# Hybrid attention-convolution block followed by a conformer convolution and SwiGLU block

A Trainium2 kernel in Tile, and a series of changes to it. Each change is traced through the code, then its result is given.

The kernel streams weights by DMA into `raw` tiles. ScalarE and VectorE or GpSimd split each half into `hi` and `lo` tiles, and `gemm`, `gemm_t`, `conv_block` or `finish` multiplies them on TensorE with activations that are split the same way. Eight PSUM banks are shared by three tags: `acc` with four slots for products, and `tp` and `aux` with two slots each for transposes, broadcasts and scratch. `Act.pending` and `later` place the preparation of the next operand between matmuls, so that chunks are normalised, transposed and stored shortly before they are read. `build` runs attention and gated convolution, a squared-ReLU MLP, the embedding gate, a 31-tap convolution with layer norm, and a SwiGLU stage whose `finish` writes the output. Tile derives the dependencies from tile accesses, and a tile's slot returns when all its accessors are done.

## The inputs

The reference program's inputs, by name, type and shape:

~~~text
x: float32 [1, 256, 2048]
p: float32 [1, 1, 256, 256]
g_mix: float32 [1, 2048]
w_in: float32 [1, 2048, 10240]
g_q: float32 [1, 128]
g_k: float32 [1, 128]
w_conv: float32 [1, 3, 1024]
w_attn_out: float32 [1, 1024, 2048]
w_conv_out: float32 [1, 1024, 2048]
w_o: float32 [1, 2048, 2048]
g_mlp: float32 [1, 2048]
w_up: float32 [1, 2048, 8192]
w_down: float32 [1, 8192, 2048]
g_ple: float32 [1, 2048]
w_ple_gate: float32 [1, 2048, 2048]
w_ple_proj: float32 [1, 256, 2048]
meta_tokens_2: float32 [16, 2048]
rel_bias_2: float32 [32, 32]
conv_w_in_2: float32 [1, 2048, 4096]
conv_b_in_2: float32 [1, 4096]
conv_w_dw_2: float32 [1, 31, 2048]
conv_b_dw_2: float32 [1, 2048]
conv_ln_g_2: float32 [1, 2048]
conv_ln_b_2: float32 [1, 2048]
conv_w_out_2: float32 [1, 2048, 2048]
conv_b_out_2: float32 [1, 2048]
attn_w_qkv_2: float32 [0, 2048, 2560]
attn_b_qkv_2: float32 [0, 2560]
attn_sinks_2: float32 [0, 32]
attn_w_o_2: float32 [0, 2048, 2048]
attn_b_o_2: float32 [0, 2048]
norm_mix_pre_2: float32 [1, 2048]
norm_mix_post_2: float32 [1, 2048]
norm_ffn_pre_2: float32 [1, 2048]
norm_ffn_post_2: float32 [1, 2048]
ffn_w_gate_2: float32 [1, 2048, 5632]
ffn_w_up_2: float32 [1, 2048, 5632]
ffn_w_down_2: float32 [1, 5632, 2048]
~~~

## The kernel

This version passes the check below.

~~~python
from contextlib import ExitStack
import numpy as np
import concourse.bass as bass
import concourse.tile as tile
from concourse import mybir
from concourse.masks import make_identity
F32 = mybir.dt.float32
F32R = mybir.dt.float32r
BF16 = mybir.dt.bfloat16
AF = mybir.ActivationFunctionType
ALU = mybir.AluOpType
AX = mybir.AxisListType
PSUM = bass.MemoryType.PSUM
P = 128
S = 256
D = 2048
KT = D // P
C = 512
NC4 = D // C
META = 16
SM = S + META
NH = 8
FF1 = 8192
FF2 = 5632
RMS_EPS = 1e-6
LN_EPS = 1e-5
TAPS = 31
PAD = TAPS - 1 - META
BIG = 3.0e38
ROWS = {}
def _rows():
    at = 0
    for name, n in (
        ("g_mix", 16), ("g_mlp", 16), ("g_ple", 16), ("g_pre", 16), ("ln_g", 16), ("ln_b", 16),
        ("g_fpre", 16), ("b_in", 32), ("b_dw", 16), ("g_q", 1), ("g_k", 1), ("w_conv", 24),
        ("w_dw", TAPS * 16),
    ):
        ROWS[name] = at
        at += n
    return at
NROWS = _rows()
NTAB = -(-NROWS // P)
W_CG_CHUNKS = [8, 9, 10, 11, 6, 7, 12, 13, 14, 15, 16, 17, 18, 19]
FF2_GROUPS = [(0, 8), (8, 8), (16, 6)]
CW = 256
POOL_TAPS, POOL_TAPS_LAST, PE_TAPS_LAST, LATE_TAPS = 4, 7, 16, 8
class Act(list):
    def __init__(self, tiles):
        super().__init__(tiles)
        self.pending = []
        self.ahead = 2
    def need(self, k):
        while self.pending and self.pending[0][0] <= k + self.ahead:
            self.pending.pop(0)[1]()
class Kernel:
    RAW, HL, LEAD = 3, 5, 3
    def __init__(self, ctx, tc, a):
        self.tc, self.nc, self.a = tc, tc.nc, a
        pool = lambda name, bufs, **kw: ctx.enter_context(tc.tile_pool(name=name, bufs=bufs, **kw))
        self.const = pool("const", 1)
        self.rawp = pool("raw", self.RAW)
        self.hlp = pool("hl", self.HL)
        self.actp = pool("act", 4)
        self.m8p = pool("m8", 4)
        self.t2p = pool("t2", 4)
        self.smp = pool("sm", 2)
        self.accp = pool("acc", 4, space=PSUM)
        self.tpp = pool("tp", 2, space=PSUM)
        self.auxp = pool("aux", 2, space=PSUM)
        self.units = []
        self.n_loaded = self.n_split = self.n_taken = 0
        self.raws, self.parts, self.halves = {}, {}, []
        self.todo = []
        self.limit = 1 << 30
        self.lead = self.LEAD
        self.pool_lo = set()
    def plan(self, ap, half_units=2, pool_lo=False):
        u = len(self.units)
        self.units.append((ap, half_units))
        for i in range(half_units):
            if pool_lo:
                self.pool_lo.add(len(self.halves))
            self.halves.append((u, i))
    def plan_pair(self, ap0, ap1, pool_lo=(False, False)):
        at = len(self.halves)
        self.plan(ap0, pool_lo=pool_lo[0])
        self.plan(ap1, pool_lo=pool_lo[1])
        h, on = self.halves[at:], [at + i in self.pool_lo for i in range(4)]
        self.halves[at:] = [h[0], h[2], h[1], h[3]]
        self.pool_lo -= set(range(at, at + 4))
        self.pool_lo |= {at + i for i, j in enumerate((0, 2, 1, 3)) if on[j]}
    def load(self):
        u = self.n_loaded
        if u >= len(self.units):
            return
        ap, n = self.units[u]
        raw = self.rawp.tile([P, 2 * 1024], F32, name=f"raw{u}", tag="raw")
        self.raws[u] = raw
        self.nc.sync.dma_start(raw[:, :n * 1024], ap)
        self.n_loaded += 1
    def split(self):
        i = self.n_split
        if i >= len(self.halves):
            return
        u, j = self.halves[i]
        while self.n_loaded <= u:
            self.load()
        raw = self.raws[u][:, j * 1024:(j + 1) * 1024]
        hi = self.hlp.tile([P, 1024], F32R, name=f"hi{i}", tag="hi")
        lo = self.hlp.tile([P, 1024], F32R, name=f"lo{i}", tag="lo")
        self.nc.scalar.activation(hi, raw, AF.Copy)
        eng = self.nc.gpsimd if i in self.pool_lo else self.nc.vector
        eng.tensor_tensor(lo, raw, hi.bitcast(F32), op=ALU.subtract)
        self.parts[i] = (hi, lo)
        self.n_split += 1
        if self.n_split < len(self.halves):
            while self.n_loaded < min(len(self.units), min(u for u, _ in self.halves[self.n_split:self.n_split + 3]) + self.RAW):
                self.load()
    def take(self):
        i = self.n_taken
        while self.n_split <= min(i + self.lead, self.limit - 1, len(self.halves) - 1):
            self.split()
        self.n_taken += 1
        due = [f for n, f in self.todo if n <= i]
        self.todo = [(n, f) for n, f in self.todo if n > i]
        for f in due:
            f()
        return self.parts.pop(i)
    def fill(self):
        while self.n_split < min(self.n_taken + self.LEAD, len(self.halves)):
            self.split()
    def later(self, n, f):
        self.todo.append((self.n_taken + n - 1, f))
    def flush(self):
        while self.todo:
            todo, self.todo = self.todo, []
            for _, f in todo:
                f()
    def small(self, tag, n=8, bufs=None):
        return self.smp.tile([P, n], F32, name=tag, tag=tag, **({"bufs": bufs} if bufs else {}))
    def t2(self, name):
        return self.t2p.tile([P, C], F32, name=name, tag="t2")
    def rows(self, name, i, n=1):
        at = ROWS[name] + i
        return self.tab[:, at:at + n]
    def sumsq(self, x, out, parts=P):
        junk = self.smp.tile([P, C], BF16, name="junk", tag="junk", bufs=1)
        self.nc.scalar.activation(junk[:parts, :x.shape[-1]], x, AF.Square, accum_out=out)
    def rstd(self, sums, out, power=-0.5, count=D, eps=RMS_EPS):
        parts, n = out.shape[0], out.shape[1]
        v = self.small("rs_v")[:parts]
        if sums.shape[-1] > n:
            self.nc.vector.reduce_sum(v[:, :n], sums, axis=AX.X)
            sums = v[:, :n]
        self.nc.vector.tensor_scalar(v[:, :n], sums, 1.0 / count, eps, op0=ALU.mult, op1=ALU.add)
        e = self.mhalf if power == -0.5 else self.mone
        self.nc.gpsimd.tensor_tensor(out, v[:, :n], e[:parts, :n], op=ALU.pow)
    def new_act(self, name, halves=2):
        return Act([self.actp.tile([P, 8, 2, SM], F32R, name=f"{name}{i}", tag="act") for i in range(halves)])
    def put(self, act, kt, off, src, n=1, scale=None, width=S):
        t = act[kt // 8]
        k = kt % 8
        hi = t[:, k:k + n, 0, off:off + width]
        lo = t[:, k:k + n, 1, off:off + width]
        if n == 1:
            hi, lo = t[:, k, 0, off:off + width], t[:, k, 1, off:off + width]
        if scale is None:
            self.nc.scalar.activation(hi, src, AF.Copy)
            self.nc.vector.tensor_tensor(lo, src, hi.bitcast(F32), op=ALU.subtract)
        else:
            self.nc.scalar.activation(hi, src, AF.Copy, scale=scale)
            self.nc.vector.scalar_tensor_tensor(lo, src, scale, hi.bitcast(F32), op0=ALU.mult, op1=ALU.subtract)
    def turn(self, srcs, act, kt0, gain, off=0):
        tps = []
        for jj in range(2):
            tp = self.tpp.tile([P, 2, S], F32, name="tp", tag="tp")
            for j in range(2):
                for h in range(2):
                    k = 2 * jj + j
                    self.nc.tensor.transpose(tp[:, j, h * P:(h + 1) * P], srcs[h][:, k * P:(k + 1) * P], self.ident)
            tps.append(tp)
        for j in range(2):
            for jj in range(2):
                k = kt0 + 2 * jj + j
                self.put(act, k, off, tps[jj][:, j, :], scale=self.rows(gain, k))
    def acc(self, name="acc"):
        return [self.accp.tile([P, C], F32, name=f"{name}{h}", tag="acc") for h in range(2)]
    def gemm(self, act, k0, nk, *outs, last=True):
        mm = self.nc.tensor.matmul
        for kk in range(0, nk, 2):
            for out in outs:
                act.need(k0 + kk)
                hi, lo = self.take()
                for j in range(2):
                    k = k0 + kk + j
                    act.need(k)
                    t, kq = act[k // 8], k % 8
                    st, en = kk + j == 0, last and kk + j == nk - 1
                    w_hi, w_lo = hi[:, j * C:(j + 1) * C], lo[:, j * C:(j + 1) * C]
                    for h in range(2):
                        s = slice(h * P, (h + 1) * P)
                        mm(out[h], t[:, kq, 0, s], w_hi, start=st, stop=False)
                        mm(out[h], t[:, kq, 0, s], w_lo, start=False, stop=False)
                        mm(out[h], t[:, kq, 1, s], w_hi, start=False, stop=en)
    def gemm_t(self, act, nk, n=1):
        mm = self.nc.tensor.matmul
        outs = [[self.accp.tile([P, 2, S], F32, name=f"acct{b}", tag="acc") for b in range(2)] for _ in range(n)]
        for kk in range(0, nk, 4):
            for out in outs:
                act.need(kk)
                hi, lo = self.take()
                for j in range(4):
                    k = kk + j
                    act.need(k)
                    x = act[k // 8][:, k % 8, :, :S]
                    for b in range(2):
                        c = slice(j * CW + b * P, j * CW + (b + 1) * P)
                        if k == 0:
                            mm(out[b], hi[:, c], x, start=True, stop=False)
                            mm(out[b][:, 0], lo[:, c], x[:, 0], start=False, stop=False)
                        else:
                            mm(out[b][:, 0], lo[:, c], x[:, 0], start=False, stop=False)
                            mm(out[b], hi[:, c], x, start=False, stop=k == nk - 1)
        ts = []
        for out in outs:
            t = self.t2("gt").rearrange("p (b s) -> p b s", b=2)
            for b in range(2):
                self.nc.scalar.activation(t[:, b], out[b][:, 1], AF.Copy)
            for b in range(2):
                self.nc.vector.tensor_tensor(t[:, b], out[b][:, 0], t[:, b], op=ALU.add)
            ts.append(t)
        return ts if n > 1 else ts[0]
    def bcast(self, rows):
        out = self.auxp.tile([P, len(rows), S], F32, name="bc", tag="aux")
        n = len(rows)
        for h in range(2):
            dg = self.smp.tile([P, 384], F32, name="dg", tag="w", bufs=5)
            for i, r in enumerate(rows):
                self.nc.vector.tensor_scalar(dg[:, i * P:(i + 1) * P], self.ident, r[:, h:h + 1], None, op0=ALU.mult)
            self.nc.tensor.matmul(out[:, :, h * P:(h + 1) * P], self.ones,
                                  dg[:, :n * P].rearrange("p (a b) -> p a b", a=n), start=True, stop=True)
        return out
    def over2(self, row):
        return row.unsqueeze(1).to_broadcast([P, 2, S])
    def setup(self):
        nc, a = self.nc, self.a
        warm = self.small("warm")
        nc.gpsimd.memset(warm, 0.0)
        nc.scalar.activation(warm, warm, AF.Copy)
        self.res = self.const.tile([P, 2, D], F32, name="res")
        x = a["x"].rearrange("(h p) d -> p h d", p=P)
        self.tab = self.const.tile([P, NTAB * P], F32, name="tab")
        raw = self.m8p.tile([P, 2064], F32, name="tab_raw", tag="m8")
        full = NROWS // P
        nc.scalar.dma_start(raw[:, :P], a["table"][:P, :])
        for n in range(NC4):
            nc.sync.dma_start(self.res[:, :, n * C:(n + 1) * C], x[:, :, n * C:(n + 1) * C])
            u, i = divmod(n, 2)
            if i == 0:
                self.raws[u] = self.rawp.tile([P, 2 * 1024], F32, name=f"raw{u}", tag="raw")
                self.n_loaded += 1
            c = slice(i * 1024, (i + 1) * 1024)
            nc.sync.dma_start(self.raws[u][:, c], self.units[u][0][:, c])
        nc.scalar.dma_start(raw[:, P:full * P].rearrange("p (i c) -> p i c", c=P),
                            a["table"][P:full * P, :].rearrange("(i p) c -> p i c", p=P))
        n = NROWS - full * P
        if n:
            nc.scalar.dma_start(raw[:n, full * P:(full + 1) * P], a["table"][full * P:, :])
        self.tab_raw = raw
        self.load()
        self.ident = self.const.tile([P, P], F32, name="ident")
        make_identity(nc, self.ident)
        self.ones = self.const.tile([P, P], F32, name="ones")
        nc.gpsimd.memset(self.ones, 1.0)
        self.mhalf = self.const.tile([P, 8], F32, name="mhalf")
        nc.gpsimd.memset(self.mhalf, -0.5)
        self.mone = self.const.tile([P, 8], F32, name="mone")
        nc.gpsimd.memset(self.mone, -1.0)
        self.mask = self.const.tile([P, P], F32, name="mask")
        nc.gpsimd.memset(self.mask, BIG)
        nc.gpsimd.affine_select(self.mask, self.mask, pattern=[[-1, P]], compare_op=ALU.is_ge, fill=-BIG, base=0,
                                channel_multiplier=1)
    def table(self, first, last):
        nc = self.nc
        tp = self.auxp.tile([P, C], F32, name="tp", tag="aux")
        for i in range(first, last):
            n = min(P, NROWS - i * P)
            nc.tensor.transpose(tp[:, (i - first) * P:(i - first) * P + n], self.tab_raw[:n, i * P:(i + 1) * P],
                                self.ident[:n, :n])
        w = min(last * P, NROWS) - first * P
        nc.vector.tensor_copy(self.tab[:, first * P:first * P + w], tp[:, :w])
    def chunk(self, t, n):
        return [t[:, h, n * C:(n + 1) * C] for h in range(2)]
    def stats(self, n, tag="stat"):
        if n == 0:
            self.stat = self.smp.tile([P, 2, NC4], F32, name=tag, tag="stat")
        for h in range(2):
            self.sumsq(self.res[:, h, n * C:(n + 1) * C], self.stat[:, h, n:n + 1])
    def row_scale(self, name, power=-0.5):
        r = self.const.tile([P, 2], F32, name=name)
        self.rstd(self.stat, r, power)
        return r
    def project_in(self):
        nc = self.nc
        xT = self.new_act("xT")
        r1 = self.const.tile([P, 2], F32, name="r1")
        self.lead = 1
        self.table(0, 1)
        self.split()
        def part(n):
            self.turn(self.chunk(self.res, n), xT, 4 * n, "g_mix")
            if n == 0:
                for i in range(1, NTAB, 4):
                    self.later(2, lambda i=i: self.table(i, min(i + 4, NTAB)))
            self.later(2, lambda: self.stats(n))
            if n == NC4 - 1:
                self.later(2, lambda: self.rstd(self.stat, r1))
                self.lead = self.LEAD
        xT.pending = [(4 * n, lambda n=n: part(n)) for n in range(NC4)]
        qk = self.actp.tile([P, 2, NH, S], F32, name="qk", tag="act")
        for i in range(4):
            ps = self.acc()
            self.gemm(xT, 0, KT, ps)
            if i == 0:
                g = self.rows("g_q", 0)
                nc.vector.tensor_scalar(g, g, float(P) ** -0.5, None, op0=ALU.mult)
            self.qk_norm(ps, r1, qk[:, i // 2], 4 * (i % 2), "g_q" if i < 2 else "g_k")
        v = self.m8p.tile([P, 2, 1024], F32, name="v", tag="m8")
        for i in range(2):
            ps = self.acc()
            self.gemm(xT, 0, KT, ps)
            for h in range(2):
                nc.scalar.activation(v[:, h, i * C:(i + 1) * C], ps[h], AF.Copy, scale=r1[:, h:h + 1])
        self.oT = self.new_act("oT", 1)
        for h in range(NH):
            self.later(1 + 3 * h, lambda h=h: self.attend(h, qk, v))
        bc = self.bcast([r1])
        r1b = self.smp.tile([P, S], F32, name="r1b", tag="bc", bufs=2)
        nc.vector.tensor_copy(r1b, bc[:, 0])
        r1s = self.smp.tile([P, S], F32, name="r1s", tag="bc", bufs=2)
        nc.vector.tensor_tensor(r1s, r1b, r1b, op=ALU.mult)
        cc = self.m8p.tile([P, 8, S], F32, name="cc", tag="m8")
        for i in range(4):
            t = self.gemm_t(xT, KT)
            nc.vector.tensor_tensor(cc[:, 2 * i:2 * i + 2], t, self.over2(r1s), op=ALU.mult)
        uT = self.m8p.tile([P, 8, S + 2], F32, name="uT", tag="m8")
        nc.gpsimd.memset(uT[:, :, 0:2], 0.0)
        cv = self.m8p.tile([P, 8, S], F32, name="cv", tag="m8")
        for i in range(4):
            t = self.gemm_t(xT, KT)
            nc.vector.tensor_tensor(uT[:, 2 * i:2 * i + 2, 2:2 + S], t, cc[:, 2 * i:2 * i + 2], op=ALU.mult)
            for k in range(3):
                for c in range(2 * i, 2 * i + 2):
                    w = self.rows("w_conv", k * 8 + c)
                    if k == 0:
                        nc.vector.tensor_scalar(cv[:, c], uT[:, c, 0:S], w, None, op0=ALU.mult)
                    else:
                        nc.vector.scalar_tensor_tensor(cv[:, c], uT[:, c, k:k + S], w, cv[:, c],
                                                       op0=ALU.mult, op1=ALU.add)
            nc.vector.tensor_tensor(cv[:, 2 * i:2 * i + 2], cv[:, 2 * i:2 * i + 2], self.over2(r1b), op=ALU.mult)
        self.yT = self.new_act("yT", 1)
        for i in range(4):
            t = self.gemm_t(xT, KT)
            nc.vector.tensor_tensor(t, t, cv[:, 2 * i:2 * i + 2], op=ALU.mult)
            self.put(self.yT, 2 * i, 0, t, n=2)
        self.sig = []
        for g in range(2):
            ts = [self.m8p.tile([P, 8, S], F32, name=f"sig{g}{h}", tag="m8") for h in range(2)]
            self.sig.append(ts)
            for i in range(8):
                t = self.gemm_t(xT, KT)
                nc.vector.tensor_tensor(t, t, self.over2(r1b), op=ALU.mult)
                j = 2 * i % 8
                nc.scalar.activation(ts[i // 4][:, j:j + 2], t, AF.Sigmoid)
    def qk_norm(self, ps, r1, dst, head0, gain):
        nc = self.nc
        fs = []
        for h in range(2):
            f = self.t2("f")
            nc.scalar.activation(f, ps[h], AF.Copy, scale=r1[:, h:h + 1])
            ss = self.small("qk_ss")
            for j in range(4):
                self.sumsq(f[:, j * P:(j + 1) * P], ss[:, j:j + 1])
            rs = self.small("qk_rs")
            self.rstd(ss[:, 0:4], rs[:, 0:4], count=P)
            nc.vector.tensor_tensor(f.rearrange("p (a b) -> p a b", a=4), f.rearrange("p (a b) -> p a b", a=4),
                                    rs[:, 0:4].unsqueeze(2).to_broadcast([P, 4, P]), op=ALU.mult)
            fs.append(f)
        def go():
            for jj in range(2):
                tp = self.tpp.tile([P, 2, S], F32, name="tp", tag="tp")
                for j in range(2):
                    for h in range(2):
                        k = 2 * jj + j
                        nc.tensor.transpose(tp[:, j, h * P:(h + 1) * P], fs[h][:, k * P:(k + 1) * P], self.ident)
                nc.scalar.activation(dst[:, head0 + 2 * jj:head0 + 2 * jj + 2, :], tp, AF.Copy, scale=self.rows(gain, 0))
        self.later(3, go)
    def attend(self, hd, qk, v):
        nc = self.nc
        q, k = qk[:, 0, hd], qk[:, 1, hd]
        sc = self.auxp.tile([P, 384], F32, name="sc", tag="aux")
        nc.tensor.matmul(sc[:, 0:128], q[:, 0:128], k[:, 0:128], start=True, stop=True)
        nc.tensor.matmul(sc[:, 128:384], q[:, 128:256], k, start=True, stop=True)
        pr = self.smp.tile([P, 384], F32, name="pr", tag="w", bufs=5)
        st = self.small("at_st")
        nc.vector.tensor_tensor(pr[:, 0:128], sc[:, 0:128], self.mask, op=ALU.min)
        nc.vector.tensor_copy(pr[:, 128:256], sc[:, 128:256])
        nc.vector.tensor_tensor(pr[:, 256:384], sc[:, 256:384], self.mask, op=ALU.min)
        for b, s in enumerate((slice(0, 128), slice(128, 384))):
            nc.vector.reduce_max(st[:, b:b + 1], pr[:, s], axis=AX.X)
        nc.vector.tensor_scalar(st[:, 2:4], st[:, 0:2], -1.0, None, op0=ALU.mult)
        for b, s in enumerate((slice(0, 128), slice(128, 384))):
            nc.scalar.activation(pr[:, s], pr[:, s], AF.Exp, bias=st[:, 2 + b:3 + b], accum_out=st[:, 4 + b:5 + b])
        nc.vector.reciprocal(st[:, 6:8], st[:, 4:6])
        for b, s in enumerate((slice(0, 128), slice(128, 384))):
            nc.vector.tensor_scalar(pr[:, s], pr[:, s], st[:, 6 + b:7 + b], None, op0=ALU.mult)
        def turn():
            tp = self.auxp.tile([P, 384], F32, name="pt", tag="aux")
            for i in range(3):
                nc.tensor.transpose(tp[:, i * P:(i + 1) * P], pr[:, i * P:(i + 1) * P], self.ident)
            pt = self.smp.tile([P, 384], F32, name="ptT", tag="w", bufs=5)
            nc.scalar.activation(pt, tp, AF.Copy)
            def out():
                o = self.auxp.tile([P, S], F32, name="o", tag="aux")
                c = slice(hd * P, (hd + 1) * P)
                nc.tensor.matmul(o, v[:, 0, c], pt[:, 0:256], start=True, stop=False)
                nc.tensor.matmul(o[:, 128:256], v[:, 1, c], pt[:, 256:384], start=False, stop=True)
                self.put(self.oT, hd, 0, o)
            self.later(1, out)
        self.later(2, turn)
    def merge(self):
        nc = self.nc
        mT = self.new_act("mT")
        for i in range(8):
            j = 2 * i % 8
            t = self.gemm_t(self.oT, 8)
            nc.vector.tensor_tensor(t, t, self.sig[0][i // 4][:, j:j + 2], op=ALU.mult)
            y = self.gemm_t(self.yT, 8)
            nc.vector.tensor_tensor(y, y, self.sig[1][i // 4][:, j:j + 2], op=ALU.mult)
            nc.vector.tensor_tensor(t, t, y, op=ALU.add)
            self.put(mT, 2 * i, 0, t, n=2)
        rT = self.new_act("rT")
        for n in range(NC4):
            ps = self.acc()
            self.gemm(mT, 0, KT, ps)
            self.residual(n, ps)
            self.later(2, lambda n=n: self.turn(self.chunk(self.res, n), rT, 4 * n, "g_mlp"))
        return rT
    def residual(self, n, ps, scale=None, stats=True):
        for h in range(2):
            r = self.res[:, h, n * C:(n + 1) * C]
            if scale is None:
                self.nc.vector.tensor_tensor(r, ps[h], r, op=ALU.add)
            else:
                self.nc.vector.scalar_tensor_tensor(r, ps[h], scale[:, h:h + 1], r, op0=ALU.mult, op1=ALU.add)
        if stats:
            self.stats(n)
    def mlp(self, rT):
        nc = self.nc
        r2 = self.row_scale("r2", -1.0)
        groups = FF1 // D
        for g in range(groups):
            fT = self.new_act("fT")
            for i in range(8):
                t = self.gemm_t(rT, KT)
                nc.vector.scalar_tensor_tensor(t, t, 0.0, t, op0=ALU.max, op1=ALU.mult)
                self.put(fT, 2 * i, 0, t, n=2)
            if g == groups - 1:
                pT = self.new_act("pT")
            for n in range(NC4):
                ps = self.acc()
                self.gemm(fT, 0, KT, ps)
                self.residual(n, ps, r2, stats=g == groups - 1)
                if g == groups - 1:
                    self.later(2, lambda n=n: self.turn(self.chunk(self.res, n), pT, 4 * n, "g_ple"))
        return pT
    def embed(self, pT):
        nc = self.nc
        r3 = self.row_scale("r3")
        pe = self.pe
        for n in range(NC4):
            ps = self.acc()
            self.gemm(pT, 0, KT, ps)
            sg = []
            for h in range(2):
                t = self.t2("sg")
                nc.scalar.activation(t, ps[h], AF.Sigmoid, scale=r3[:, h:h + 1])
                sg.append(t)
            ps = self.acc()
            self.gemm(pe, 0, 2, ps)
            for h in range(2):
                nc.vector.tensor_tensor(sg[h], ps[h], sg[h], op=ALU.mult)
                r = self.res[:, h, n * C:(n + 1) * C]
                nc.vector.tensor_tensor(r, r, sg[h], op=ALU.add)
            self.stats(n)
        r4 = self.row_scale("r4")
        hT = self.new_act("hT")
        for q in range(2):
            self.put(hT, 8 * q, 0, self.meta[:, 8 * q * META:8 * (q + 1) * META], n=8, width=META)
        def part(n):
            hs = []
            for h in range(2):
                t = self.t2("hn")
                nc.vector.tensor_scalar(t, self.res[:, h, n * C:(n + 1) * C], r4[:, h:h + 1], None, op0=ALU.mult)
                hs.append(t)
            self.turn(hs, hT, 4 * n, "g_pre", off=META)
        hT.pending = [(4 * n, lambda n=n: part(n)) for n in range(NC4)]
        return hT
    def load_ple(self):
        nc = self.nc
        raw = self.m8p.tile([P, 2, 256], F32, name="p_raw", tag="m8")
        nc.gpsimd.dma_start(raw, self.a["p"].rearrange("(h p) d -> p h d", p=P))
        self.pe = Act([self.m8p.tile([P, 2, 2, S], F32R, name="pe", tag="m8")])
        def go():
            tp = self.tpp.tile([P, 2, S], F32, name="tp", tag="tp")
            for j in range(2):
                for h in range(2):
                    nc.tensor.transpose(tp[:, j, h * P:(h + 1) * P], raw[:, h, j * P:(j + 1) * P], self.ident)
            self.put(self.pe, 0, 0, tp, n=2)
        self.later(8, go)
    def load_meta(self):
        nc = self.nc
        raw = self.m8p.tile([P, 2064], F32, name="meta_raw", tag="m8")
        m = raw[:META, :D]
        nc.gpsimd.dma_start(m, self.a["meta"])
        self.meta = self.const.tile([P, KT * META], F32, name="meta")
        def go():
            st = self.small("meta_st")
            for n in range(NC4):
                self.sumsq(m[:, n * C:(n + 1) * C], st[:META, n:n + 1], META)
            r = self.small("meta_r")
            self.rstd(st[:META, 0:4], r[:META, 0:1])
            nc.vector.tensor_scalar(m, m, r[:META, 0:1], None, op0=ALU.mult)
            def turn():
                tp = self.tpp.tile([P, KT, META], F32, name="tp", tag="tp")
                for k in range(KT):
                    nc.tensor.transpose(tp[:, k, :], m[:, k * P:(k + 1) * P], self.ident[:META, :META])
                g = self.rows("g_pre", 0, KT).unsqueeze(2).to_broadcast([P, KT, META])
                nc.vector.tensor_tensor(self.meta.rearrange("p (k m) -> p k m", k=KT), tp, g, op=ALU.mult)
            self.later(3, turn)
        self.later(8, go)
    def conv_block(self, hT):
        nc = self.nc
        mm = nc.tensor.matmul
        vs = [self.m8p.tile([P, 8, S], F32, name=f"vs{h}", tag="m8") for h in range(2)]
        self.vs = vs
        self.bo = self.broadcast_row("b_out")
        self.gp = self.broadcast_row("g_post")
        self.bst = [self.const.tile([P, 8, 6], F32, name=f"bst{h}") for h in range(2)]
        diag = self.actp.tile([P, PE_TAPS_LAST, P], F32, name="diag", tag="act")
        for blks in [(b,) for b in range(KT)]:
            pas = [[self.accp.tile([P, C], F32, name="pa", tag="acc")[:, :SM] for _ in range(2)] for _ in blks]
            if blks[0] == KT - 1:
                self.limit = self.n_taken + 4
            for k0 in range(0, KT, 4):
                for pa in pas:
                    hT.need(k0)
                    hi, lo = self.take()
                    for j in range(4):
                        k = k0 + j
                        hT.need(k)
                        t, kq = hT[k // 8], k % 8
                        for g in range(2):
                            c = slice(j * CW + g * P, j * CW + (g + 1) * P)
                            mm(pa[g], hi[:, c], t[:, kq, 0, :], start=k == 0, stop=False)
                            mm(pa[g], hi[:, c], t[:, kq, 1, :], start=False, stop=False)
                            mm(pa[g], lo[:, c], t[:, kq, 0, :], start=False, stop=k == KT - 1)
                i = 4 * (blks[0] - 2) + k0 // 4
                if 0 <= i < PE_TAPS_LAST:
                    nc.scalar.activation(diag[:, i], self.ident, AF.Copy,
                                         scale=self.rows("w_dw", (TAPS - 1 - i) * 16 + KT - 1))
            for blk, pa in zip(blks, pas):
                self.taps(blk, pa, diag)
        self.limit = 1 << 30
        self.late()
        self.flush()
        return self.layer_norm()
    def taps(self, blk, pa, diag):
        nc = self.nc
        last = blk == KT - 1
        sg = self.t2("sg")[:, :SM]
        nc.scalar.activation(sg, pa[1], AF.Sigmoid, bias=self.rows("b_in", 16 + blk))
        u = self.smp.tile([P, 384], F32, name="u31", tag="w", bufs=5)
        nc.vector.memset(u[:, :PAD], 0.0)
        nc.vector.scalar_tensor_tensor(u[:, PAD:PAD + SM], pa[0], self.rows("b_in", blk), sg, op0=ALU.add, op1=ALU.mult)
        if blk < KT - 1:
            self.split()
        if blk:
            self.late()
        out = self.vs[blk // 8][:, blk % 8]
        w = lambda t: self.rows("w_dw", t * 16 + blk)
        x = lambda t: u[:, t:t + S]
        n_pool = POOL_TAPS_LAST if last else POOL_TAPS
        end = TAPS - (PE_TAPS_LAST if last else 0)
        two, prod = self.t2("two"), self.t2("prod")
        nc.scalar.activation(two[:, :S], x(0), AF.Identity, scale=w(0), bias=self.rows("b_dw", blk))
        nc.scalar.activation(two[:, S:], x(1), AF.Copy, scale=w(1))
        if last:
            ps = self.tpp.tile([P, S], F32, name="pt", tag="tp")
            for t in range(end, TAPS):
                nc.tensor.matmul(ps, diag[:, TAPS - 1 - t], x(t), start=t == end, stop=t == TAPS - 1)
        c = [prod[:, :S], prod[:, S:]]
        for n in range(n_pool):
            if n > 1:
                c.append(self.smp.tile([P, 384], F32, name="prod", tag="w", bufs=5)[:, :S])
            nc.scalar.activation(c[n], x(2 + n), AF.Copy, scale=w(2 + n))
            if last and n:
                nc.gpsimd.tensor_tensor(c[0], c[0], c[n], op=ALU.add)
        if not last:
            def sums():
                for n in range(1, n_pool):
                    nc.gpsimd.tensor_tensor(c[0], c[0], c[n], op=ALU.add)
            self.later(1, sums)
        cs = [self.auxp.tile([P, S], F32, name=f"cs{i}", tag="aux") for i in range(2)]
        acc = [two[:, :S], two[:, S:]]
        def run(t0, t1):
            for t in range(t0, t1):
                o = out if t == end - 1 else cs[t % 2]
                nc.vector.scalar_tensor_tensor(o, x(t), w(t), acc[t % 2], op0=ALU.mult, op1=ALU.add)
                acc[t % 2] = o
        def rest():
            run(mid, end)
            nc.vector.tensor_tensor(out, acc[end % 2], out, op=ALU.add)
            nc.vector.tensor_tensor(out, out, c[0], op=ALU.add)
            if last:
                nc.vector.tensor_tensor(out, ps, out, op=ALU.add)
        mid = end if last else end - LATE_TAPS
        run(2 + n_pool, mid)
        self.late = rest
        if blk % 2 == 0:
            return
        def go():
            tp = self.tpp.tile([P, 2, 2, P], F32, name="tp", tag="tp")
            for j in range(2):
                v = self.vs[blk // 8][:, blk % 8 - 1 + j]
                for h in range(2):
                    nc.tensor.transpose(tp[:, h, j], v[:, h * P:(h + 1) * P], self.ident)
            for h in range(2):
                nc.vector.bn_stats(self.bst[h][:, blk // 2], tp[:, h].rearrange("p a b -> p (a b)"))
        self.later(7, go)
    def layer_norm(self):
        nc = self.nc
        mv = self.const.tile([P, 2, 2], F32, name="mv")
        lr = self.const.tile([P, 2], F32, name="lr")
        for h in range(2):
            nc.vector.bn_aggr(mv[:, h, :], self.bst[h])
        bm = self.bcast([mv[:, :, 0]])
        self.rstd(mv[:, :, 1], lr, count=1, eps=LN_EPS)
        self.fill()
        br = self.bcast([lr])
        sT = self.new_act("sT")
        made = {}
        pair = lambda k: self.vs[k // 8][:, k % 8:k % 8 + 2]
        def center(k, op, by):
            if k < KT:
                nc.vector.tensor_tensor(pair(k), pair(k), self.over2(by[:, 0]), op=op)
        def gate(k):
            if k < KT:
                v = pair(k)
                sg = made[k] = self.t2("sg").rearrange("p (a b) -> p a b", a=2)
                for j in range(2):
                    g, b = self.rows("ln_g", k + j), self.rows("ln_b", k + j)
                    nc.scalar.activation(sg[:, j], v[:, j], AF.Sigmoid, scale=g, bias=b)
                    nc.vector.tensor_scalar(v[:, j], v[:, j], g, b, op0=ALU.mult, op1=ALU.add)
                center(k + 2, ALU.mult, br)
                nc.vector.tensor_tensor(sg, v, sg, op=ALU.mult)
        def part(k):
            self.put(sT, k, 0, made[k], n=2)
            gate(k + 2)
            center(k + 6, ALU.subtract, bm)
        for k in (0, 2, 4):
            center(k, ALU.subtract, bm)
        center(0, ALU.mult, br)
        gate(0)
        sT.ahead = 1
        sT.pending = [(k, lambda k=k: part(k)) for k in range(0, KT, 2)]
        return sT
    def broadcast_row(self, name):
        t = self.m8p.tile([P, 2064], F32, name=name, tag="m8")
        self.nc.gpsimd.dma_start(t[:, :D], self.a[name].to_broadcast([P, D]))
        return t
    def conv_out(self, sT):
        nc = self.nc
        bo, gp = self.bo, self.gp
        us = [self.m8p.tile([P, 2064], F32, name=f"u2{h}", tag="m8") for h in range(2)]
        st = self.smp.tile([P, 2, NC4], F32, name="stat", tag="stat")
        def gain(n):
            s = slice(n * C, (n + 1) * C)
            for h in range(2):
                nc.gpsimd.tensor_tensor(us[h][:, s], us[h][:, s], gp[:, s], op=ALU.mult)
        for ns in ((0, 1), (2,), (3,)):
            pss = [self.acc() for _ in ns]
            self.gemm(sT, 0, KT, *pss)
            for n, ps in zip(ns, pss):
                s = slice(n * C, (n + 1) * C)
                for h in range(2):
                    nc.vector.tensor_tensor(us[h][:, s], ps[h], bo[:, s], op=ALU.add)
                    self.sumsq(us[h][:, s], st[:, h, n:n + 1])
                if n < NC4 - 1:
                    gain(n)
        self.stat = st
        r5 = self.row_scale("r5")
        gain(NC4 - 1)
        gT = self.new_act("gT")
        def add(n):
            if n < NC4:
                s = slice(n * C, (n + 1) * C)
                for h in range(2):
                    r = self.res[:, h, s]
                    nc.vector.scalar_tensor_tensor(r, us[h][:, s], r5[:, h:h + 1], r, op0=ALU.mult, op1=ALU.add)
        def part(n):
            add(n + 1)
            self.turn(self.chunk(self.res, n), gT, 4 * n, "g_fpre")
            self.later(1, lambda: self.stats(n))
            if n == NC4 - 1:
                self.later(1, lambda: self.rstd(self.stat, self.r6))
                self.later(3, lambda: nc.vector.tensor_copy(self.r6b, self.bcast([self.r6])[:, 0]))
        self.r6 = self.const.tile([P, 2], F32, name="r6")
        self.r6b = self.smp.tile([P, S], F32, name="r6b", tag="bc", bufs=2)
        add(0)
        gT.pending = [(4 * n, lambda n=n: part(n)) for n in range(NC4)]
        return gT
    def swiglu(self, gT):
        nc = self.nc
        r6b = self.r6b
        ys = [self.m8p.tile([P, 2064], F32, name=f"ys{h}", tag="m8") for h in range(2)]
        gf = self.broadcast_row("g_fpost")
        st = self.smp.tile([P, 2, NC4], F32, name="stat", tag="stat")
        for gi, (c0, nch) in enumerate(FF2_GROUPS):
            fT = self.new_act("fT")
            for n in range(nch):
                if gi == n == 0:
                    z, u = self.gemm_t(gT, KT, 2)
                else:
                    z, u = self.gemm_t(gT, KT), None
                nc.vector.tensor_tensor(z, z, self.over2(r6b), op=ALU.mult)
                sg = self.t2("sg").rearrange("p (a b) -> p a b", a=2)
                nc.scalar.activation(sg, z, AF.Sigmoid)
                nc.vector.tensor_tensor(z, z, sg, op=ALU.mult)
                u = u or self.gemm_t(gT, KT)
                nc.vector.tensor_tensor(u, u, self.over2(r6b), op=ALU.mult)
                nc.vector.tensor_tensor(u, u, z, op=ALU.mult)
                self.put(fT, 2 * n, 0, u, n=2)
            end = gi == len(FF2_GROUPS) - 1
            for n in range(NC4):
                if end and n == NC4 - 1:
                    break
                s = slice(n * C, (n + 1) * C)
                ps = self.acc()
                self.gemm(fT, 0, 2 * nch, ps)
                for h in range(2):
                    if gi == 0:
                        nc.scalar.activation(ys[h][:, s], ps[h], AF.Copy)
                    else:
                        nc.vector.tensor_tensor(ys[h][:, s], ps[h], ys[h][:, s], op=ALU.add)
                    if end:
                        self.sumsq(ys[h][:, s], st[:, h, n:n + 1])
                        nc.gpsimd.tensor_tensor(ys[h][:, s], ys[h][:, s], gf[:, s], op=ALU.mult)
        self.stat = st
        self.finish(fT, 2 * nch, ys, gf, st)
    def finish(self, fT, nk, ys, gf, st):
        nc = self.nc
        n = NC4 - 1
        s = slice(n * C, (n + 1) * C)
        ps = self.acc()
        split = max(0, nk - 2 * self.HL)
        self.gemm(fT, 0, split, ps, last=False)
        parts = {k: self.take() for k in range(split, nk, 2)}
        r7 = self.const.tile([P, 2], F32, name="r7")
        for h in range(2):
            for k in range(split, nk):
                hi, lo = parts[k - k % 2]
                t, kq, c = fT[k // 8], k % 8, slice(k % 2 * C, (k % 2 + 1) * C)
                x = t[:, kq, :, h * P:(h + 1) * P]
                nc.tensor.matmul(ps[h], x[:, 0], hi[:, c], start=k == 0, stop=False)
                nc.tensor.matmul(ps[h], x[:, 0], lo[:, c], start=False, stop=False)
                nc.tensor.matmul(ps[h], x[:, 1], hi[:, c], start=False, stop=k == nk - 1)
            y, yg = ys[h][:, s], self.t2("yg")
            nc.vector.tensor_tensor(y, ps[h], y, op=ALU.add)
            self.sumsq(y, st[:, h, n:n + 1])
            nc.vector.tensor_tensor(yg, y, gf[:, s], op=ALU.mult)
            self.rstd(st[:, h:h + 1], r7[:, h:h + 1])
            out = self.a["out"][h * P:(h + 1) * P, :]
            for i in range(NC4):
                q = slice(i * C, (i + 1) * C)
                r, y = self.res[:, h, q], ys[h][:, q] if i < NC4 - 1 else yg
                if i < NC4 - 1:
                    nc.vector.scalar_tensor_tensor(r, y, r7[:, h:h + 1], r, op0=ALU.mult, op1=ALU.add)
                else:
                    nc.scalar.activation(y, y, AF.Copy, scale=r7[:, h:h + 1])
                    nc.gpsimd.tensor_tensor(r, y, r, op=ALU.add)
                nc.sync.dma_start(out[:, q], r)
    def schedule_stream(self):
        a = self.a
        for n in range(6):
            for k in range(4):
                self.plan(a["w_qkv"][n, k])
        for n in range(28):
            for k in range(2):
                self.plan(a["w_cg"][n, k])
        for n in range(8):
            self.plan(a["w_attn_out"][n, 0])
            self.plan(a["w_conv_out"][n, 0])
        for n in range(NC4):
            for k in range(4):
                self.plan(a["w_o"][n, k])
        for g in range(FF1 // D):
            for n in range(8):
                for k in range(2):
                    self.plan(a["w_up"][8 * g + n, k])
            for n in range(NC4):
                for k in range(4):
                    self.plan(a["w_down"][n, 4 * g + k])
        for n in range(NC4):
            for k in range(4):
                self.plan(a["w_gate"][n, k])
            self.plan(a["w_proj"][n, 0], 1)
        for n in range(KT):
            for k in range(2):
                self.plan(a["c_in"][n, k], pool_lo=True)
        for k in range(4):
            self.plan_pair(a["c_out"][0, k], a["c_out"][1, k], (True, k == 0))
        for n in range(2, NC4):
            for k in range(4):
                self.plan(a["c_out"][n, k])
        for c0, nch in FF2_GROUPS:
            for n in range(c0, c0 + nch):
                if n == 0:
                    for k in range(2):
                        self.plan_pair(a["f_gate"][0, k], a["f_up"][0, k])
                    continue
                for w in ("f_gate", "f_up"):
                    for k in range(2):
                        self.plan(a[w][n, k])
            for n in range(NC4):
                for k in range(c0 // 2, (c0 + nch) // 2):
                    self.plan(a["f_down"][n, k])
    def build(self):
        self.schedule_stream()
        self.setup()
        self.project_in()
        rT = self.merge()
        self.load_ple()
        self.load_meta()
        pT = self.mlp(rT)
        hT = self.embed(pT)
        sT = self.conv_block(hT)
        gT = self.conv_out(sT)
        self.swiglu(gT)
def _blocks(w, rows=4, width=C):
    k, n = w.shape
    t = w.reshape(k // (P * rows), rows, P, n // width, width).transpose(3, 0, 2, 1, 4)
    return np.ascontiguousarray(t).reshape(n // width, k // (P * rows), P, rows * width)
def _layout(i):
    f = lambda name: np.asarray(i[name])
    out = {"x": f("x")[0], "p": f("p")[0, 0], "meta": f("meta_tokens_2")}
    w_in = f("w_in")[0].reshape(D, 20, C)
    out["w_qkv"] = _blocks(w_in[:, :6].reshape(D, -1))
    out["w_cg"] = _blocks(w_in[:, W_CG_CHUNKS].reshape(D, -1), 8, CW)
    for to, of, rows, width in (
        ("w_attn_out", "w_attn_out", 8, CW), ("w_conv_out", "w_conv_out", 8, CW), ("w_o", "w_o", 4, C),
        ("w_up", "w_up", 8, CW), ("w_down", "w_down", 4, C), ("w_gate", "w_ple_gate", 4, C),
        ("w_proj", "w_ple_proj", 2, C), ("c_out", "conv_w_out_2", 4, C), ("f_gate", "ffn_w_gate_2", 8, CW),
        ("f_up", "ffn_w_up_2", 8, CW), ("f_down", "ffn_w_down_2", 4, C),
    ):
        out[to] = _blocks(f(of)[0], rows, width)
    ci = f("conv_w_in_2")[0].reshape(D, 2, KT, P).transpose(0, 2, 1, 3).reshape(D, 2 * D)
    out["c_in"] = _blocks(ci, 8, CW)
    table = [f(n).reshape(-1, P) for n in (
        "g_mix", "g_mlp", "g_ple", "norm_mix_pre_2", "conv_ln_g_2", "conv_ln_b_2", "norm_ffn_pre_2", "conv_b_in_2",
        "conv_b_dw_2", "g_q", "g_k", "w_conv", "conv_w_dw_2")]
    out["table"] = np.concatenate(table)
    out["b_out"] = f("conv_b_out_2").reshape(1, D)
    out["g_post"] = f("norm_mix_post_2").reshape(1, D)
    out["g_fpost"] = f("norm_ffn_post_2").reshape(1, D)
    return {k: np.ascontiguousarray(v) for k, v in out.items()}
def kernel(**inputs):
    import concourse.bacc as bacc
    from concourse.bass_utils import run_bass_kernel_spmd
    nc = bacc.Bacc("TRN2", target_bir_lowering=False, num_devices=1)
    arrays = _layout(inputs)
    aps = {
        n: nc.dram_tensor(f"in_{n}", v.shape, mybir.dt.from_np(v.dtype), kind="ExternalInput").ap()
        for n, v in arrays.items()
    }
    aps["out"] = nc.dram_tensor("out", (S, D), F32, kind="ExternalOutput").ap()
    with tile.TileContext(nc) as tc, ExitStack() as ctx, tc.manual_schedule():
        Kernel(ctx, tc, aps).build()
    r = run_bass_kernel_spmd(nc, [{f"in_{n}": v for n, v in arrays.items()}], core_ids=[0])
    return r.results[0]["out"].reshape(1, S, D)
~~~

## The check

Each version is built for the chip and then run in the instruction-level simulator with its race detector on. The run must end, and the outputs must be finite and agree with the reference within bounds. A version can fail by a data race (a PSUM bank conflict among them), a semaphore race, a deadlock, NaN or inf, wrong values, a read of memory that it has not written, or a refusal by the build. The simulator fills memory that was never written with NaN and refuses most reads of bytes that still belong to an earlier tile. Tile gives a tile its slot at its first write; tiles of one tag take their slots in the order in which the code first writes them, while other ready work may be reordered; a deadlock over slots is found when the kernel is built.

## Change 1, to the kernel above

~~~diff
--- before.py
+++ after.py
@@ -230,6 +230,10 @@
                 self.nc.vector.tensor_tensor(t[:, b], out[b][:, 0], t[:, b], op=ALU.add)
             ts.append(t)
         return ts if n > 1 else ts[0]
+    def warm(self, n):
+        t = self.tpp.tile([P, P], F32, name="warm", tag="tp")
+        for _ in range(n):
+            self.nc.tensor.matmul(t, self.ident, self.ident, start=True, stop=True)
     def bcast(self, rows):
         out = self.auxp.tile([P, len(rows), S], F32, name="bc", tag="aux")
         n = len(rows)
@@ -305,6 +309,7 @@
         xT = self.new_act("xT")
         r1 = self.const.tile([P, 2], F32, name="r1")
         self.lead = 1
+        self.warm(6)
         self.table(0, 1)
         self.split()
         def part(n):
@@ -658,18 +663,20 @@
             if k < KT:
                 v = pair(k)
                 sg = made[k] = self.t2("sg").rearrange("p (a b) -> p a b", a=2)
+                z = self.t2("z").rearrange("p (a b) -> p a b", a=2)
                 for j in range(2):
                     g, b = self.rows("ln_g", k + j), self.rows("ln_b", k + j)
                     nc.scalar.activation(sg[:, j], v[:, j], AF.Sigmoid, scale=g, bias=b)
-                    nc.vector.tensor_scalar(v[:, j], v[:, j], g, b, op0=ALU.mult, op1=ALU.add)
+                    nc.vector.tensor_scalar(z[:, j], v[:, j], g, b, op0=ALU.mult, op1=ALU.add)
                 center(k + 2, ALU.mult, br)
-                nc.vector.tensor_tensor(sg, v, sg, op=ALU.mult)
+                nc.vector.tensor_tensor(sg, z, sg, op=ALU.mult)
         def part(k):
             self.put(sT, k, 0, made[k], n=2)
+            center(k + 4, ALU.subtract, bm)
             gate(k + 2)
-            center(k + 6, ALU.subtract, bm)
-        for k in (0, 2, 4):
-            center(k, ALU.subtract, bm)
+        center(0, ALU.subtract, bm)
+        center(2, ALU.subtract, bm)
+        self.warm(12)
         center(0, ALU.mult, br)
         gate(0)
         sT.ahead = 1
@@ -699,6 +706,7 @@
                 if n < NC4 - 1:
                     gain(n)
         self.stat = st
+        self.warm(8)
         r5 = self.row_scale("r5")
         gain(NC4 - 1)
         gT = self.new_act("gT")
@@ -767,6 +775,9 @@
         self.gemm(fT, 0, split, ps, last=False)
         parts = {k: self.take() for k in range(split, nk, 2)}
         r7 = self.const.tile([P, 2], F32, name="r7")
+        base = self.small("r7b")
+        nc.vector.reduce_sum(base[:, :2], st[:, :, :n], axis=AX.X)
+        nc.vector.tensor_scalar(base[:, :2], base[:, :2], 1.0 / D, RMS_EPS, op0=ALU.mult, op1=ALU.add)
         for h in range(2):
             for k in range(split, nk):
                 hi, lo = parts[k - k % 2]
@@ -779,17 +790,14 @@
             nc.vector.tensor_tensor(y, ps[h], y, op=ALU.add)
             self.sumsq(y, st[:, h, n:n + 1])
             nc.vector.tensor_tensor(yg, y, gf[:, s], op=ALU.mult)
-            self.rstd(st[:, h:h + 1], r7[:, h:h + 1])
+            v = self.small("r7v")[:, h:h + 1]
+            nc.vector.tensor_scalar(v, st[:, h, n:n + 1], 1.0 / D, base[:, h:h + 1], op0=ALU.mult, op1=ALU.add)
+            nc.gpsimd.tensor_tensor(r7[:, h:h + 1], v, self.mhalf[:, h:h + 1], op=ALU.pow)
             out = self.a["out"][h * P:(h + 1) * P, :]
-            for i in range(NC4):
-                q = slice(i * C, (i + 1) * C)
-                r, y = self.res[:, h, q], ys[h][:, q] if i < NC4 - 1 else yg
-                if i < NC4 - 1:
-                    nc.vector.scalar_tensor_tensor(r, y, r7[:, h:h + 1], r, op0=ALU.mult, op1=ALU.add)
-                else:
-                    nc.scalar.activation(y, y, AF.Copy, scale=r7[:, h:h + 1])
-                    nc.gpsimd.tensor_tensor(r, y, r, op=ALU.add)
-                nc.sync.dma_start(out[:, q], r)
+            for c0, c1 in ((0, 256), (256, 512), (512, 1024), (1024, 1536), (1536, 2048)):
+                r, y = self.res[:, h, c0:c1], ys[h][:, c0:c1] if c1 < D else yg
+                nc.vector.scalar_tensor_tensor(r, y, r7[:, h:h + 1], r, op0=ALU.mult, op1=ALU.add)
+                nc.sync.dma_start(out[:, c0:c1], r)
     def schedule_stream(self):
         a = self.a
         for n in range(6):
~~~

The change adds dummy `warm` matmuls at three call sites, gives `gate` a separate `z` tile with centring moved to `k + 4`, and computes `r7` from a precomputed `base` with new output chunks. Two things are to be checked: whether every pair in `vs` has `bm` subtracted before it is multiplied by `br`, and whether `base` plus the last column of `st` yields the full `r7`.

`center(0, ALU.subtract, bm)` and `center(2, ALU.subtract, bm)` stand before `center(0, ALU.mult, br)`, and `gate(0)` multiplies pair 2. After that `part(k)` subtracts from pair `k + 4`, and the `gate(k + 2)` on its next line multiplies that same pair. Parts 0 to 10 so cover pairs 4 to 14, and `if k < KT` drops the rest. Tile orders both updates of a pair in code order, so all eight pairs become (v − `bm`)·`br`. Each gate writes `sg` and `z`, two of four `t2` slots.

In `finish`, `n` is 3, and the last group of `swiglu` has written columns 0 to 2 of `st`. `base` is their sum over `D` plus `RMS_EPS`. Column 3 is written by `self.sumsq` and added once with factor `1.0 / D`, so `v` is the full mean plus one epsilon, and `mhalf` supplies the power −0.5. The five chunks meet from 0 to 2048, and only the last, 512 wide, reads `yg`.

Each `warm` tile reads only `self.ident`, has no reader, and follows the readers of every earlier `tp` tile.

Verdict: it passes the check.

Result: the version passed the check.

## Change 2, on top of change 1

~~~diff
--- before.py
+++ after.py
@@ -498,6 +498,7 @@
                 r = self.res[:, h, n * C:(n + 1) * C]
                 nc.vector.tensor_tensor(r, r, sg[h], op=ALU.add)
             self.stats(n)
+        self.warm(12)
         r4 = self.row_scale("r4")
         hT = self.new_act("hT")
         for q in range(2):
@@ -667,16 +668,15 @@
                 for j in range(2):
                     g, b = self.rows("ln_g", k + j), self.rows("ln_b", k + j)
                     nc.scalar.activation(sg[:, j], v[:, j], AF.Sigmoid, scale=g, bias=b)
-                    nc.vector.tensor_scalar(z[:, j], v[:, j], g, b, op0=ALU.mult, op1=ALU.add)
+                    nc.vector.tensor_scalar(v[:, j], v[:, j], g, b, op0=ALU.mult, op1=ALU.add)
                 center(k + 2, ALU.mult, br)
-                nc.vector.tensor_tensor(sg, z, sg, op=ALU.mult)
+                nc.vector.tensor_tensor(sg, v, sg, op=ALU.mult)
         def part(k):
             self.put(sT, k, 0, made[k], n=2)
-            center(k + 4, ALU.subtract, bm)
             gate(k + 2)
-        center(0, ALU.subtract, bm)
-        center(2, ALU.subtract, bm)
-        self.warm(12)
+            center(k + 6, ALU.subtract, bm)
+        for k in (0, 2, 4):
+            center(k, ALU.subtract, bm)
         center(0, ALU.mult, br)
         gate(0)
         sT.ahead = 1
~~~

The change adds a `warm(12)` call in `embed`, and in `layer_norm` drops its `warm(12)`, restores the earlier centring order and computes the gate's affine in `v` again, leaving `z` allocated. Two things are to be checked: whether the `warm` tile in `embed` gets a `tp` slot without a circular wait, and whether the `t2` slots rotate correctly with a `z` that no instruction accesses.

`tpp` has two slots. Before the call in `embed`, the last `tp` tiles are the two of the `turn` that fills chunk 3 of `pT`; `later(2, ...)` runs it at the second `take` of `embed`, and its four `put` calls read both tiles there. The `warm` tile therefore waits only for instructions written before it. Its twelve matmuls read `self.ident` alone and nothing reads the tile, so its slot returns before the `turn` calls of `hT` need it.

`z` is created by `self.t2("z")` and viewed by `rearrange`; no instruction writes or reads it. Tile gives a slot at the first write, so `z` takes none of the four `t2` slots. Only `sg` rotates: `put` reads `made[k]` before `gate(k + 2)` writes the next one.

Pairs 0, 2 and 4 are subtracted up front. `part(k)` multiplies pair `k + 4` through `gate(k + 2)`, then subtracts from pair `k + 6`. Pair 6 is subtracted in `part(0)` and multiplied in `part(2)`; pair 14 in `part(8)` and `part(10)`. Every subtraction precedes its multiplication.

Verdict: it passes the check.

Result: the version passed the check.

## Change 3, on top of change 1

~~~diff
--- before.py
+++ after.py
@@ -498,6 +498,7 @@
                 r = self.res[:, h, n * C:(n + 1) * C]
                 nc.vector.tensor_tensor(r, r, sg[h], op=ALU.add)
             self.stats(n)
+        self.warm(12)
         r4 = self.row_scale("r4")
         hT = self.new_act("hT")
         for q in range(2):
@@ -790,14 +791,17 @@
             nc.vector.tensor_tensor(y, ps[h], y, op=ALU.add)
             self.sumsq(y, st[:, h, n:n + 1])
             nc.vector.tensor_tensor(yg, y, gf[:, s], op=ALU.mult)
-            v = self.small("r7v")[:, h:h + 1]
-            nc.vector.tensor_scalar(v, st[:, h, n:n + 1], 1.0 / D, base[:, h:h + 1], op0=ALU.mult, op1=ALU.add)
-            nc.gpsimd.tensor_tensor(r7[:, h:h + 1], v, self.mhalf[:, h:h + 1], op=ALU.pow)
+            self.rstd(st[:, h:h + 1], r7[:, h:h + 1])
             out = self.a["out"][h * P:(h + 1) * P, :]
-            for c0, c1 in ((0, 256), (256, 512), (512, 1024), (1024, 1536), (1536, 2048)):
-                r, y = self.res[:, h, c0:c1], ys[h][:, c0:c1] if c1 < D else yg
-                nc.vector.scalar_tensor_tensor(r, y, r7[:, h:h + 1], r, op0=ALU.mult, op1=ALU.add)
-                nc.sync.dma_start(out[:, c0:c1], r)
+            for i in range(NC4):
+                q = slice(i * C, (i + 1) * C)
+                r, y = self.res[:, h, q], ys[h][:, q] if i < NC4 - 1 else yg
+                if i < NC4 - 1:
+                    nc.vector.scalar_tensor_tensor(r, y, r7[:, h:h + 1], r, op0=ALU.mult, op1=ALU.add)
+                else:
+                    nc.scalar.activation(y, y, AF.Copy, scale=r7[:, h:h + 1])
+                    nc.gpsimd.tensor_tensor(r, y, r, op=ALU.add)
+                nc.sync.dma_start(out[:, q], r)
     def schedule_stream(self):
         a = self.a
         for n in range(6):
~~~

The change adds a `warm(12)` call in `embed` and returns the tail of `finish` to `rstd` and four equal output chunks, keeping the computation of `base`. Two things are to be checked: whether `rstd` reads all four columns of `st` for row half `h` after the last `sumsq`, and whether the `warm` tile in `embed` gets a `tp` slot without a circular wait.

`st` has shape `[P, 2, NC4]`, so `st[:, h:h + 1]` holds four sums against one output column. In `rstd` the test `sums.shape[-1] > n` is 4 > 1, and `reduce_sum` adds all four. Columns 0 to 2 come from the last group of `swiglu`; column 3 comes from `self.sumsq(y, st[:, h, n:n + 1])`, two statements before `rstd` in the same pass over `h`. Tile records that write and the read, so the sum waits for it. `base` is written into its own `r7b` slot and read only by its own scaling in place. The four chunks of 512 cover 2048 columns, and the last takes `yg`, scaled on ScalarE and then added on GpSimd.

`tpp` has two slots. Every `tp` tile before the call in `embed`, apart from the unread `warm` tile of `project_in`, is written and read within one call: the last `turn` of `mlp` runs at the second `take` of `embed` and its `put` calls read both tiles. The `warm` tile needs one freed slot and `self.ident`. It has no reader, so its slot returns after twelve matmuls, before the `turn` calls of `hT`. No wait points forward.

Verdict: it passes the check.

Result: the version passed the check.

## Change 4, on top of change 1

~~~diff
--- before.py
+++ after.py
@@ -231,7 +231,7 @@
             ts.append(t)
         return ts if n > 1 else ts[0]
     def warm(self, n):
-        t = self.tpp.tile([P, P], F32, name="warm", tag="tp")
+        t = self.auxp.tile([P, P], F32, name="warm", tag="aux")
         for _ in range(n):
             self.nc.tensor.matmul(t, self.ident, self.ident, start=True, stop=True)
     def bcast(self, rows):
@@ -498,6 +498,7 @@
                 r = self.res[:, h, n * C:(n + 1) * C]
                 nc.vector.tensor_tensor(r, r, sg[h], op=ALU.add)
             self.stats(n)
+        self.warm(12)
         r4 = self.row_scale("r4")
         hT = self.new_act("hT")
         for q in range(2):
~~~

The change moves the `warm` tile from tag `tp` to tag `aux` at every call site and adds a `warm(12)` call in `embed`. Two things are to be checked: whether the `warm` tile in `embed` gets an `aux` slot without a circular wait, and whether the one in `layer_norm` can get its slot without waiting on work ordered behind it, given the lifetimes of `bm` and `br`.

`embed` writes no other `aux` tile. The earlier ones, from `table`, `attend`, `bcast` and the unread `warm` of `project_in`, have no reader outside `project_in`, so its `warm` tile gets one of two slots, reads `self.ident` and frees it after twelve matmuls.

In `layer_norm`, `bm` and `br` occupy both `aux` slots when `self.warm(12)` comes third. `bm` is last read by `center(14, ...)` in `part(10)`, `br` by `gate(12)` in that part. The parts run inside the `gemm` of `conv_out`, whose matmuls stand behind the warm matmuls. With `lead` 3, the third `take` splits a sixth `hi` tile, while `hl` has five slots; `part(4)` follows it, at `act.need(3)`.

The Trainium skill's page "PSUM — Partial Sum Buffer" gives strict FIFO queues for ScalarE and VectorE and program order for matmuls. The warm matmul waits for `bm` or `br`. Their readers from `part(4)` on follow a VectorE `lo` in `put` that needs a ScalarE copy. That copy is queued behind the sixth `hi`, which waits for the first `hi` to be freed by `gemm` matmuls, which wait behind warm. The circle closes.

Verdict: it deadlocks.

Result: the version deadlocked.

~~~text
DeadlockException: Deadlock detected!
Tile warm_14556 (needed by I-14557, InstMatmult from kernel.py::236) is waiting for a slot of tag 'aux' of pool 'aux' (bufs=2); all of that tag's slots are held by bc_14521, bc_14545.
Tile hi585_14641 (needed by I-14643, InstActivation from kernel.py::111) is waiting for a slot of tag 'hi' of pool 'hl' (bufs=5); all of that tag's slots are held by hi580_14531, hi581_14535, hi582_14539, hi583_14596, hi584_14625.
Tile raw297_14672 (needed by I-14673, InstDMACopy from kernel.py::99) is waiting for a slot of tag 'raw' of pool 'raw' (bufs=3); all of that tag's slots are held by raw294_14296, raw295_14543, raw296_14600.
If the tiles on a line above must be live at the same time, raise bufs= for their tag or give some of them another tag.
[cut]
~~~
